# A change to a kernel

A Trainium2 kernel in Tile. Each change is traced through the code before it is run; then its result is given, and at the end why.

## The inputs

From the reference program:

~~~python
D_MODEL = 1024
BATCH = 1
SEQ = 256
DEPTH = 1
HEAD_DIM = 64
N_SWA_HEADS = 8
N_SWA_KV = 2
WINDOW = 128
BLOCK = 128
N_DSA_HEADS = 4
N_IDX_HEADS = 4
IDX_DIM = 64
TOPK_MAX = 256
N_MEM_HEADS = 4
MEM_LEN = 256
N_BRANCH = 3
D_FF = 4 * D_MODEL
ROPE_THETA = 10000.0
EPS = 1e-6
SWA_WIDTH = N_SWA_HEADS * HEAD_DIM
SWA_KV_WIDTH = N_SWA_KV * HEAD_DIM
DSA_WIDTH = N_DSA_HEADS * HEAD_DIM
MEM_WIDTH = N_MEM_HEADS * HEAD_DIM
IN_SPLITS = (SWA_WIDTH, SWA_KV_WIDTH, SWA_KV_WIDTH,
             DSA_WIDTH, HEAD_DIM, HEAD_DIM,
             N_IDX_HEADS * IDX_DIM, IDX_DIM, N_IDX_HEADS,
             MEM_WIDTH, N_BRANCH * D_MODEL)
D_IN = sum(IN_SPLITS)
DEPTH_2 = 2
N_A_LAYERS = DEPTH_2 // 2
N_B_LAYERS = DEPTH_2 - N_A_LAYERS
DN_ALPHA = (2.0 * DEPTH_2) ** 0.25
DN_BETA = (8.0 * DEPTH_2) ** -0.25
LN_EPS = 1e-5
FFN_DIM = int(math.ceil(8 * D_MODEL / 3 / 256)) * 256
SGU_HIDDEN = 4 * D_MODEL
SGU_HALF = SGU_HIDDEN // 2
SGU_GROUPS = 8
SGU_CHUNK = 128
N_HEADS = 16
def setup_inputs(seed=0):
    out = dict(first_inputs(seed))
    for name, value in second_inputs(seed + 1).items():
        if name != "x":
            out[name + "_2"] = value
    return out
def setup_inputs(seed=0):
    import zlib
    import numpy as np
    out = dict(_drawn_inputs(seed))
    spreads = {}
    factors = {'g_mix': 3.291,
     'b_gate': 8.0,
     'sinks': 23.624,
     'g_mem': 8.0,
     'g_mlp': 3.131,
     'g_final': 2.758,
     'rel_table_2': 4.062,
     'sgu_ln_g_2': 8.0,
     'sgu_ln_b_2': 51.02,
     'sgu_b_s_2': 4.737,
     'cmp_b1_2': 22.891}
    for name, (base, spread) in spreads.items():
        noise = np.random.default_rng([zlib.crc32(name.encode()), seed]).standard_normal(out[name].shape)
        drawn = base * np.exp(spread * noise) if base else spread * noise
        out[name] = jnp.asarray(drawn.astype(out[name].dtype))
    for name, factor in factors.items():
        out[name] = (out[name] * factor).astype(out[name].dtype)
    return out
~~~

## The kernel

This version passes the check below. Parts that the changes do not touch are left out, as marked.

~~~python
import math
from contextlib import ExitStack
import numpy as np
import concourse.bass as bass
import concourse.tile as tile
from concourse import mybir
import concourse._compat as _compat
def _quiet(msg, *args, **kwargs):
    pass
_compat.warn_once_per_call_stack = _quiet
_compat.log.warn_once_per_call_stack = _quiet
try:
    bass.log.warn_once_per_call_stack = _quiet
except Exception:
    pass
F32 = mybir.dt.float32
F32R = mybir.dt.float32r
I32 = mybir.dt.int32
AF = mybir.ActivationFunctionType
OP = mybir.AluOpType
AX = mybir.AxisListType
S = 256
D = 1024
KT = 8
EPS = 1e-6
LN_EPS = 1e-5
ALPHA = float(np.float32(4.0 ** 0.25))
BIG = 1e30
REPL = -3e38
class Null:
    def __getattr__(self, n):
        return self
    def __call__(self, *a, **k):
        return self
    def __getitem__(self, i):
        return self
    def __enter__(self):
        return self
    def __exit__(self, *a):
        return False
def flat(t):
    return t.rearrange("p a b -> p (a b)")
# ... lines 43 to 69 left out
class Stream:
    def __init__(self, nc, raw, hi, lo, specs, ahead_dma, ahead_prep):
        self.nc, self.raw, self.hi, self.lo = nc, raw, hi, lo
        self.dry = specs is None
        self.specs = [] if self.dry else specs
        self.i = self.nd = self.np = 0
        self.ad, self.ap = ahead_dma, ahead_prep
        self.r, self.t = {}, {}
    def load(self):
        ap, a, b = self.specs[self.nd]
        r = self.raw.tile([128, a, b], F32, name="wr")
        self.nc.sync.dma_start(r, ap)
        self.r[self.nd] = r
        self.nd += 1
    def prep(self):
# ... lines 85 to 87 left out
        for i in range(2):
            v = r[:, i * a // 2:(i + 1) * a // 2]
            h = self.hi.tile([128, a // 2, b], F32R, name="wh")
            l = self.lo.tile([128, a // 2, b], F32R, name="wl")
# ... lines 92 to 96 left out
    def pump(self):
        if self.dry:
            return
        n = len(self.specs)
        while self.nd < min(n, self.i + self.ad):
            self.load()
        while self.np < min(n, self.i + self.ap):
            self.prep()
    def get(self, w, r0, nk, c0, c1, pump=True):
        if self.dry:
            ap = w[r0:r0 + nk * 128, c0:c1].rearrange("(k p) n -> p k n", p=128)
            self.specs.append((ap, nk, c1 - c0))
            return [(Null(), Null()), (Null(), Null())]
        self.i += 1
        if pump or self.np < self.i:
            self.pump()
        return self.t.pop(self.i - 1)
class Ker:
    def __init__(self, tc, nc, I, C, ccols, out, specs):
        self.tc, self.nc, self.I, self.C, self.cc, self.out, self.specs = tc, nc, I, C, ccols, out, specs
        self.dry = specs is None
    def pool(self, name, bufs=1, **k):
        return Null() if self.dry else self.tc.tile_pool(name=name, bufs=bufs, **k)
    def run(self, stop=None):
        self.stop = stop
        with ExitStack() as es:
            P = lambda n, b=1, **k: es.enter_context(self.pool(n, b, **k))
# ... lines 124 to 133 left out
    def bank(self, tag="u"):
        return self.ps.tile([128, 512], F32, name=tag, tag=tag)
    def big(self, shape, dt=F32):
        return self.bp.tile(shape, dt, name="big", tag="big")
    def med(self, shape, dt=F32):
        return self.mp.tile(shape, dt, name="med", tag="med")
    def t2(self, shape, dt=F32):
        return self.tp.tile(shape, dt, name="t2", tag="t2")
    def small(self, n=1, name="s"):
        return self.sm.tile([128, n], F32, name=f"{name}{n}", tag=f"{name}{n}")
    def new_xT(self):
        return self.big([128, KT, S], F32R), self.big([128, KT, S], F32R)
    def load_cst(self, n, pool):
        a, b = self.cc[n]
        self.c[n] = pool.tile([128, b - a], F32, name="c_" + n)
        self.nc.scalar.dma_start(self.c[n], self.C[:, a:b])
    def cst(self, n):
        return self.c[n]
    def col(self, n, k):
        g, r = self.vec[n]
        return self.vt[g][:, r + k:r + k + 1]
    def dump(self, name, rows):
        if self.stop == name:
            for t in range(2):
                self.nc.sync.dma_start(self.out[0, t * 128:(t + 1) * 128], rows(t))
            return True
    def const(self):
        nc, I = self.nc, self.I
# ... lines 162 to 164 left out
        self.ident = self.cst("ident")
        self.vec, self.vt = {}, []
        for g, names in enumerate((("ln_g_2", "ln_b_2", "g_mix", "g_mem", "g_mlp", "g_final"),
# ... lines 168 to 179 left out
            t = self.cp.tile([128, 128], F32, name=f"vt{g}")
            nc.vector.tensor_copy(t[:, :r], ps[:, :r])
            self.vt.append(t)
    def mm3(self, out, lh, ll, rh, rl, start, stop, **k):
        mm = self.nc.tensor.matmul
        mm(out, lh, rh, start=start, stop=False, **k)
        mm(out, lh, rl, start=False, stop=False, **k)
        mm(out, ll, rh, start=False, stop=stop, **k)
    def up(self, w, xh, xl, ps):
        for f in range(2):
            o = ps[:, f * S:(f + 1) * S]
            fs = slice(f * 128, (f + 1) * 128)
            for k in range(KT):
                wh, wl = w[k // 4]
                self.mm3(o, wh[:, k % 4, fs], wl[:, k % 4, fs], xh[:, k], xl[:, k], k == 0, k == KT - 1)
    def row(self, ws, xh, xl, out, t):
        ts = slice(t * 128, (t + 1) * 128)
        k = 0
        nk = KT // len(ws)
        for wh, wl in ws:
            for i in range(nk):
                self.mm3(out, xh[:, k, ts], xl[:, k, ts], wh[:, i], wl[:, i], k == 0, k == KT - 1)
                k += 1
    def down(self, w, hh, hl, acc, t, first, last):
        ts = slice(t * 128, (t + 1) * 128)
        mm = self.nc.tensor.matmul
        for k, (wh, wl) in enumerate(w):
            st, en = first and k == 0, last and k == 1
            for a, b, s, e in ((hh, wh, st, False), (hh, wl, False, False), (hl, wh, False, en)):
                for n in range(2):
                    mm(acc[t][n], a[:, k, ts], b[:, 0, n * 512:(n + 1) * 512], start=s, stop=e)
    def down_last(self, ws, hs, acc, t):
        ts = slice(t * 128, (t + 1) * 128)
        for n, c0, c1 in ((0, 0, 512), (1, 0, 256), (1, 256, 512)):
            for i, (w, (hh, hl)) in enumerate(zip(ws, hs)):
                for k, (wh, wl) in enumerate(w):
                    ns = slice(n * 512 + c0, n * 512 + c1)
                    self.mm3(acc[t][n][:, c0:c1], hh[:, k, ts], hl[:, k, ts], wh[:, 0, ns], wl[:, 0, ns], False,
                             i == 1 and k == 1, skip_group_check=c0 > 0)
    def split(self, h, l, x):
        self.nc.scalar.copy(h, x)
        self.nc.vector.tensor_sub(l, x, h.bitcast(F32))
    def rsqrt(self, nh):
        nc = self.nc
        y, a = self.small(name="nwy"), self.small(name="nwa")
        nc.vector.tensor_scalar(y.bitcast(I32), nh.bitcast(I32), -0.5, 519526879.0, op0=OP.mult, op1=OP.add)
        for _ in range(3):
            nc.vector.tensor_scalar(a, y, y, nh, op0=OP.mult, op1=OP.mult)
            nc.vector.tensor_scalar(y, a, 1.5, y, op0=OP.add, op1=OP.mult)
        return y
    def rms_rows(self, x, n, part=None):
        nc = self.nc
        mv, nh = self.stats(x, D, part), self.small(name="nh")
        nc.vector.tensor_scalar(nh, mv[:, 0:1], mv[:, 0:1], mv[:, 1:2], op0=OP.mult, op1=OP.add)
        nc.vector.tensor_scalar(nh, nh, -0.5, -0.5 * EPS, op0=OP.mult, op1=OP.add)
        y = self.rsqrt(nh)
        for h in range(2):
            hs = slice(h * 512, (h + 1) * 512)
            nc.vector.tensor_scalar(n[:, hs], x[:, hs], y, None, op0=OP.mult)
    def stats(self, x, width, part=None):
        nc = self.nc
        cuts = [0, 512, 768, 1024] if width == D else list(range(0, width + 1, 512))
        m = len(cuts) - 1
        st, mv = self.small(m * 6, "bst"), self.small(2, "bmv")
        for i, (c0, c1) in enumerate(zip(cuts, cuts[1:])):
            if part:
                part(c0, c1)
            nc.vector.bn_stats(st[:, 6 * i:6 * i + 6], x[:, c0:c1])
        nc.vector.bn_aggr(mv, st)
        return mv
    def ln_rows(self, x, width, part=None):
        nc = self.nc
        mv, nh = self.stats(x, width, part), self.small(name="nh")
        nc.vector.tensor_scalar(nh, mv[:, 1:2], -0.5, -0.5 * LN_EPS, op0=OP.mult, op1=OP.add)
        y = self.rsqrt(nh)
        for c in range(0, width, 512):
            nc.vector.tensor_scalar(x[:, c:c + 512], x[:, c:c + 512], mv[:, 0:1], y, op0=OP.subtract, op1=OP.mult)
# ... lines 257 to 259 left out
        ts = slice(t * 128, (t + 1) * 128)
# ... lines 261 to 296 left out
    def accs(self):
        return [[self.bank("acc") for _ in range(2)] for _ in range(2)]
    def ff(self, x, ups, act, wd, acc, hooks={}):
        nc, W = self.nc, self.W
        xh, xl = x
        n = wd.shape[0] // 256
        m = 2 // len(ups)
        c1 = 256 * m
        def dn(c, pump=True):
            return W.get(wd, c * 256, 2, 0, D, pump)
        nk = KT // m
        ws = [W.get(ups[0], 0, nk, 0, c1)]
        yield
        for u in range(len(ups)):
            for k in range(0, KT, nk):
                if u or k:
                    ws.append(W.get(ups[u], k * 128, nk, 0, c1, False))
        pcs = sum(ws, [])
        np_ = len(pcs) // len(ups)
        rows = []
        for t in range(2):
            ps = self.bank()
            for u in range(len(ups)):
                self.row(pcs[u * np_:(u + 1) * np_], xh, xl, ps[:, u * c1:(u + 1) * c1], t)
            rows.append(ps)
            yield
        W.pump()
        y = [act(ps[:, :c1], ps[:, c1:], 1) for ps in rows]
        q = []
        for c in range(m, n):
            ws = [W.get(w, 0, KT, c * 256, (c + 1) * 256) for w in ups]
            pss = [self.bank() for _ in ups]
            for w, ps in zip(ws, pss):
                self.up(w, xh, xl, ps)
            if c == m:
                for i in range(m):
                    h, l = self.hl()
                    ps = self.bank()
                    for f in range(2):
                        for t in range(2):
                            o = f * S + t * 128
                            nc.tensor.transpose(ps[:, o:o + 128], y[t][:, (2 * i + f) * 128:(2 * i + f + 1) * 128],
                                                self.ident)
                    self.split(flat(h), flat(l), ps)
                    q.append((h, l))
            yv = act(pss[0], pss[-1], 0)
            h, l = self.hl()
            self.split(flat(h), flat(l), yv)
            q.append((h, l))
            if c in hooks:
                hooks[c]()
            if c < n - 1 or len(q) > 2:
                w = dn(c - m)
                h = q.pop(0)
                for t in range(2):
                    self.down(w, *h, acc, t, c == m, False)
# ... lines 353 to 356 left out
        yield
    def relu2(self, p, _, rows):
        nc = self.nc
        r = self.t2([128, 512], F32)
        y = self.t2([128, 512], F32)
        nc.scalar.activation(r, p, AF.Relu)
        nc.vector.tensor_mul(y, r, r)
        return y
    def swiglu(self, p, p3, rows):
        nc = self.nc
        n = 256 if rows else 512
        r = self.t2([128, 512], F32)
        y = self.t2([128, 512], F32)
        nc.scalar.activation(r[:, :n], p, AF.Silu)
        nc.vector.tensor_mul(y[:, :n], p3, r[:, :n])
        return y[:, :n]
    def hl(self):
        return (self.t2([128, 2, S], F32R), self.t2([128, 2, S], F32R))
    def rope_tables(self, p):
        nc, I = self.nc, self.I
        pos = p.tile([128, 2], I32, name="pos")
        nc.scalar.dma_start(pos, I["positions"].rearrange("o (t p) -> p (o t)", p=128))
        posf = p.tile([128, 2], F32, name="posf")
        nc.vector.tensor_copy(posf, pos)
        r = p.tile([128, 2, 32], F32, name="ang")
        q = p.tile([128, 2, 32], F32, name="angq")
        for t in range(2):
            nc.vector.tensor_scalar(r[:, t], self.cst("inv"), posf[:, t:t + 1], None, op0=OP.mult)
        magic = 12582912.0
        nc.vector.tensor_scalar(q, r, 1.0 / (2 * math.pi), magic, op0=OP.mult, op1=OP.add)
        nc.vector.tensor_scalar(q, q, magic, None, op0=OP.subtract)
        c1 = 6.28125
        c2 = float((np.array(2 * math.pi - c1, np.float32).view(np.int32) & ~np.int32(0xfff)).view(np.float32))
        c3 = float(np.float32(2 * math.pi - c1 - c2))
        for c in (c1, c2, c3):
            nc.vector.scalar_tensor_tensor(r, q, -c, r, op0=OP.mult, op1=OP.add)
        pif = 3.1415925
        nc.vector.tensor_scalar(r, r, pif, -pif, op0=OP.min, op1=OP.max)
        cosT = p.tile([128, 2, 64], F32, name="cosT")
        sinT = p.tile([128, 2, 64], F32, name="sinT")
        nc.scalar.activation(sinT[:, :, 32:64], r, AF.Sin)
        nc.scalar.activation(q, r, AF.Abs)
        nc.vector.tensor_scalar(q, q, -1.0, math.pi / 2, op0=OP.mult, op1=OP.add)
        nc.scalar.activation(cosT[:, :, 0:32], q, AF.Sin)
        nc.vector.tensor_copy(cosT[:, :, 32:64], cosT[:, :, 0:32])
        nc.vector.tensor_scalar(sinT[:, :, 0:32], sinT[:, :, 32:64], -1.0, None, op0=OP.mult)
        return cosT, sinT
    def rope(self, P, c0, nh, out, tmp, o0=0, paired=False):
        nc = self.nc
        n = nh * 64
        for t in range(2):
            x = P[:, t, c0:c0 + n].rearrange("p (h d) -> p h d", d=64)
            if paired:
# ... lines 410 to 412 left out
                sub = lambda a, s: a[:, :, :, s]
            else:
                v = lambda a: a[:, t, o0:o0 + n].rearrange("p (h d) -> p h d", d=64)
                bc = lambda a, s: a[:, t, None, s].to_broadcast([128, nh, s.stop - s.start])
                sub = lambda a, s: a[:, :, s]
            o, m = v(out), v(tmp)
            lo, hi = slice(0, 32), slice(32, 64)
            nc.vector.tensor_mul(o, x, bc(self.cosT, slice(0, 64)))
            nc.vector.tensor_mul(sub(m, lo), sub(x, hi), bc(self.sinT, lo))
            nc.vector.tensor_mul(sub(m, hi), sub(x, lo), bc(self.sinT, hi))
            nc.vector.tensor_add(out[:, t, o0:o0 + n], out[:, t, o0:o0 + n], tmp[:, t, o0:o0 + n])
    def pair_T(self, src, dst, scale=1.0):
        ps = self.bank()
        for t in range(2):
            self.nc.tensor.transpose(ps[:, t * 128:(t + 1) * 128], src(t), self.ident)
        self.nc.scalar.activation(dst, ps[:, :S], AF.Copy, scale=scale)
    def rms_T(self, x, t, g, xT):
        n = self.med([128, D])
        self.rms_rows(x, n)
        self.norm_T(n, t, lambda k: self.col(g, k), None, xT)
    def heads(self, H, nk, score, mask, init, nm, den, vop):
        nc = self.nc
        nb = nk // 128
        G = min(H, 8 // nb)
        po = self.bank("acc")
        for h0 in range(0, H, G):
            PT = self.med([128, 8, 128])
            for h in range(h0, h0 + G):
                ps = self.bank("acc")
                score(h, ps[:, :nk])
                e = self.t2([128, 256], F32)
                m = nm[:, h:h + 1]
                if mask is None:
                    nc.vector.tensor_reduce(m, ps[:, :nk], axis=AX.X, op=OP.min)
                    src = ps[:, :nk]
                else:
                    src = self.t2([128, 256], F32)[:, :nk]
                    nc.vector.tensor_tensor_reduce(src, ps[:, :nk], mask(h), 1.0, init(h), op0=OP.add, op1=OP.min,
                                                   accum_out=m)
                nc.scalar.activation(e[:, :nk], src, AF.Exp, bias=m, scale=-1.0, accum_out=den[:, h:h + 1])
                for b in range(nb):
                    i = (h - h0) * nb + b
                    if i % 4 == 0:
                        pt = self.bank("acc")
                    nc.tensor.transpose(pt[:, (i % 4) * 128:(i % 4 + 1) * 128], e[:, b * 128:(b + 1) * 128],
                                        self.ident)
                    if i % 4 == 3:
                        dst = flat(PT[:, i - 3:i + 1])
                        if (i // 4) % 2:
                            nc.vector.tensor_copy(dst, pt)
                        else:
                            nc.scalar.copy(dst, pt)
            for h in range(h0, h0 + G):
                for b in range(nb):
                    nc.tensor.matmul(po[:, h * 64:(h + 1) * 64], PT[:, (h - h0) * nb + b], vop(h, b),
                                     start=b == 0, stop=b == nb - 1)
        return po
    def scale_heads(self, out, po, f, H):
        v = lambda a: a.rearrange("p (h d) -> p h d", d=64)
        self.nc.vector.tensor_mul(v(out), v(po), f[:, :, None].to_broadcast([128, H, 64]))
    def rows_T(self, rows, t, nt, oh, ol, step=1):
        nc = self.nc
        ts = slice(t * 128, (t + 1) * 128)
        for j0 in range(0, nt, 4):
            m = min(4, nt - j0)
            ps = self.bank("acc")
            for j in range(m):
                nc.tensor.transpose(ps[:, j * 128:(j + 1) * 128], rows[:, (j0 + j) * 128:(j0 + j + 1) * 128], self.ident)
            v = ps.rearrange("p (j s) -> p j s", s=128)[:, :m, ::step]
            o = oh[:, j0:j0 + m, ts]
            nc.scalar.copy(o, v)
            nc.vector.tensor_sub(ol[:, j0:j0 + m, ts], v, o.bitcast(F32))
    def proj_out(self, wd, h, acc, hooks={}):
        W = self.W
        n = wd.shape[0] // 256
        dn = lambda c: W.get(wd, c * 256, 2, 0, D)
        hs = h(0)
        for c in range(n - 2):
            w = dn(c)
            nxt = h(c + 1)
            for t in range(2):
                self.down(w, *hs, acc, t, c == 0, False)
            hs = nxt
        hs = [hs, h(n - 1)]
        ws = [dn(n - 2), dn(n - 1)]
        for t in range(2):
            yield
            self.down_last(ws, hs, acc, t)
        yield
    def blocks(self):
        nc, I = self.nc, self.I
        with ExitStack() as es:
            p = es.enter_context(self.pool("b1"))
            self.tp = es.enter_context(self.pool("t2", 4))
            for n in ("swa", "causal", "inv"):
                self.load_cst(n, p)
            R, mgh, mgl = self.mixers(p)
        es = ExitStack()
        with es:
            self.tp = es.enter_context(self.pool("t2", 10))
            self.gp = es.enter_context(self.pool("gp"))
            self.p2 = es.enter_context(self.pool("p2"))
            self.chain(R, mgh, mgl)
    def rms_bound(self, R, acc, g, name, last):
        nc = self.nc
        X = self.big([128, 2, D])
        n = {}
        xT = self.new_xT()
        gB = self.bcast(self.I[g][None, :], "gB") if last else None
        def A(t):
            def part(c0, c1):
                nc.vector.tensor_add(X[:, t, c0:c1], acc[t][c0 // 512][:, c0 % 512:(c1 - 1) % 512 + 1], R[:, t, c0:c1])
            n[t] = self.med([128, D])
            self.rms_rows(X[:, t], n[t], part)
        def B(t):
            self.norm_T(n[t], t, lambda k: self.col(g, k), None, xT)
        def C(t):
            if last:
                nc.vector.scalar_tensor_tensor(X[:, t], n[t], ALPHA, gB, op0=OP.mult, op1=OP.mult)
        return A, B, C, X, xT
    def bcast(self, row, name):
        t = self.gp.tile([128, row.shape[1]], F32, name=name)
        self.nc.scalar.dma_start(t, row.to_broadcast([128, row.shape[1]]))
        return t
    def ln_bound(self, R, acc, layer, i, scale, last=False):
        nc, I = self.nc, self.I
        gB = self.bcast(I["ln_g_2"][layer, i:i + 1], "gB")
        bB = self.bcast(I["ln_b_2"][layer, i:i + 1], "bB")
        r = {}
        X = None if last else self.big([128, 2, D])
        xT = None if last else self.new_xT()
        o = (layer * 3 + i) * KT
        if not last:
            nc.vector.tensor_scalar(bB, bB, ALPHA, None, op0=OP.mult)
        def A(t):
            r[t] = self.med([128, D])
            def part(c0, c1):
                nc.vector.scalar_tensor_tensor(r[t][:, c0:c1], acc[t][c0 // 512][:, c0 % 512:(c1 - 1) % 512 + 1], scale,
                                               R[:, t, c0:c1], op0=OP.mult, op1=OP.add)
            self.ln_rows(r[t], D, part)
        def B(t):
            if last:
                nc.vector.tensor_mul(r[t], r[t], gB)
                nc.vector.tensor_add(r[t], r[t], bB)
                nc.sync.dma_start(self.out[0, t * 128:(t + 1) * 128], r[t])
                return
            self.norm_T(r[t], t, lambda k: self.col("ln_g_2", o + k), lambda k: self.col("ln_b_2", o + k), xT)
        def C(t):
            if last:
                return
            nc.vector.scalar_tensor_tensor(X[:, t], r[t], ALPHA, gB, op0=OP.mult, op1=OP.mult)
            nc.vector.tensor_add(X[:, t], X[:, t], bB)
        return A, B, C, X, xT
    def ffn(self, x, layer, i, acc, hooks={}):
        I = self.I
        return self.ff(x, [I["ffn_w1_2"][layer, i], I["ffn_w3_2"][layer, i]], self.swiglu, I["ffn_w2_2"][layer, i],
                       acc, hooks)
    def chain(self, R, mgh, mgl):
        I = self.I
        acc = self.accs()
        s = self.proj_out(I["w_out"][0], lambda c: (mgh[:, 2 * c:2 * c + 2], mgl[:, 2 * c:2 * c + 2]), acc)
        next(s)
        def step(s, bound, make):
            A, B, C, X, x = bound
            acc = self.accs() if make else None
            nxt = make(x, acc) if make else None
            self.weave(s, A, B, C, nxt)
            return nxt, X, x, acc
        s, X, x, acc = step(s, self.rms_bound(R, acc, "g_mlp", "x1", False), lambda x, acc: self.ff(
            x, [I["w_mlp_in"][0]], self.relu2, I["w_mlp_out"][0], acc))
        if self.dump("x1", lambda t: X[:, t]):
            return
        s, X, x, acc = step(s, self.rms_bound(X, acc, "g_final", "b1", True), lambda x, acc: self.ffn(x, 0, 0, acc))
        if self.dump("ab1", lambda t: X[:, t]):
            return
        s, X, x, acc = step(s, self.ln_bound(X, acc, 0, 0, 0.5), lambda x, acc: self.sgu(x, acc))
        if self.dump("ah0", lambda t: X[:, t]):
            return
        s, X, x, acc = step(s, self.ln_bound(X, acc, 0, 1, 1.0), lambda x, acc: self.ffn(x, 0, 1, acc))
        if self.dump("ah1", lambda t: X[:, t]):
            return
        s, X, x, acc = step(s, self.ln_bound(X, acc, 0, 2, 0.5), lambda x, acc: self.kv_ffn(x, acc))
        if self.dump("ah2", lambda t: X[:, t]):
            return
        s, X, x, acc = step(s, self.ln_bound(X, acc, 1, 0, 0.5), lambda x, acc: self.nsa(x, acc))
        if self.dump("ah3", lambda t: X[:, t]):
            return
        s, X, x, acc = step(s, self.ln_bound(X, acc, 1, 1, 1.0), lambda x, acc: self.ffn(x, 1, 1, acc))
        if self.dump("ah4", lambda t: X[:, t]):
            return
        step(s, self.ln_bound(X, acc, 1, 2, 0.5, True), None)
    def sgu(self, x, acc):
        nc, I, W = self.nc, self.I, self.W
        w_in = I["sgu_w_in_2"][0]
        H = 2048
# ... lines 608 to 610 left out
        for g in range(0, 8, 4):
            ps = self.bank()
            for j in range(4):
                nc.tensor.transpose(ps[:, j * 128:(j + 1) * 128], ws[:, g + j], self.ident)
            nc.vector.tensor_mul(wT[:, g:g + 4], ps.rearrange("p (g t) -> p g t", g=4),
                                 self.cst("tril_t")[:, None, :].to_broadcast([128, 4, 128]))
# ... lines 617 to 619 left out
        def vrow(ws, j, t):
            ps = self.bank()
            self.row(ws, *x, ps, t)
            nc.scalar.activation(v[t][:, j * 512:(j + 1) * 512], ps, AF.Gelu)
        def vw(j):
            c = H + j * 512
            return W.get(w_in, 0, 4, c, c + 512) + W.get(w_in, 512, 4, c, c + 512)
# ... lines 627 to 639 left out
        for i in range(2):
            hs = slice(i * 1024, (i + 1) * 1024)
            gV, bV = self.bcast(I["sgu_ln_g_2"][:, hs], "gB"), self.bcast(I["sgu_ln_b_2"][:, hs], "bB")
            for t in range(2):
                nc.vector.tensor_mul(v[t][:, hs], v[t][:, hs], gV)
                nc.vector.tensor_add(v[t][:, hs], v[t][:, hs], bV)
        u = [self.big([128, KT, S]) for _ in range(2)]
        for c in range(8):
            w = W.get(w_in, 0, KT, c * 256, (c + 1) * 256)
            ps = self.bank()
            self.up(w, *x, ps)
# ... lines 651 to 666 left out
    def toeplitz(self):
        nc, I = self.nc, self.I
        rel = self.p2.tile([32, 16], F32, name="rel")
        nc.scalar.dma_start(rel, I["rel_table_2"])
        self.load_cst("hot", self.p2)
        ps = self.bank()
# ... lines 673 to 676 left out
        scr = self.dp.tile([16, 384], F32, name="scr")
        nc.scalar.dma_start(scr, f)
        out = []
        for i in range(2):
            tp = self.big([128, 8, 256])
            if not self.dry:
                src = bass.AP(tensor=scr.tensor, offset=scr.offset + i * 8 * 384, ap=[[1, 128], [384, 8], [1, 256]])
                nc.scalar.dma_start(tp, src)
            out.append(tp)
        return out
    def kv_ffn(self, x, acc):
        nc, I, W = self.nc, self.I, self.W
        kvw = I["kv_w_2"]
        self.kv = self.big([128, 2, 2, 512])
        kvc = self.med([128, 2, 512])
        kvs = [kvc, self.kv[:, 0], self.kv[:, 1]]
        def row(ws, j, t):
            ps = self.bank()
            self.row(ws, *x, ps, t)
            nc.scalar.copy(kvs[j][:, t], ps)
        def ld(j):
            return W.get(kvw, 0, 4, j * 512, (j + 1) * 512) + W.get(kvw, 512, 4, j * 512, (j + 1) * 512)
# ... lines 699 to 705 left out
        for j in range(1, 3):
            ws = ld(j)
            for t in range(2):
                row(ws, j, t)
        self.kT = self.big([128, 2, 4, S])
        def heads_T(slot, put):
            d = self.med([128, 2, 4, 2, 64])
            for t in range(2):
                src = kvs[slot // 2][:, t, slot % 2 * 256:(slot % 2 + 1) * 256].rearrange("p (g d) -> p g d", g=4)
                nc.vector.tensor_copy(d[:, t], src[:, :, None, :].to_broadcast([128, 4, 2, 64]))
            for a in range(2):
                ps = self.bank()
                for g in range(2):
                    for t in range(2):
                        nc.tensor.transpose(ps[:, g * S + t * 128:g * S + (t + 1) * 128],
                                            d[:, t, 2 * a + g].rearrange("p a b -> p (a b)"), self.ident)
                put(a, ps.rearrange("p (g s) -> p g s", g=2))
        for slot in (2, 4):
            heads_T(slot, lambda a, ps: nc.scalar.copy(self.kT[:, slot // 2 - 1, 2 * a:2 * a + 2], ps))
        pe = self.p2.tile([128, 2, 16], F32, name="pe")
        per = self.med([32, 128])
        nc.scalar.dma_start(per, I["cmp_pe_2"].rearrange("s (j a) d -> (s j) (a d)", a=2))
        ps = self.bank()
        nc.tensor.transpose(ps[:, :32], per, self.ident[:32, :32])
        nc.vector.tensor_copy(flat(pe), ps[:, :32])
        self.w2 = self.p2.tile([128, 2, 2, 64], F32, name="w2")
        self.w2d = self.p2.tile([128, 2, 2, 64], F32, name="w2d")
# ... lines 733 to 737 left out
        for slot in range(2):
            T = self.med([128, 4, S])
            def put(a, ps):
                gs = slice(2 * a, 2 * a + 2)
                nc.scalar.copy(T[:64, gs], ps[:64])
                nc.vector.tensor_copy(T[64:, gs, :S - 1], ps[64:, :, 1:])
            heads_T(slot, put)
            flt = self.med([128, 16, 4, 15])
            if self.dry:
                src = Null()
            else:
                t0 = T[:]
                src = bass.AP(tensor=t0.tensor, offset=t0.offset, ap=[list(t0.ap[0]), [2, 16], [S, 4], [16, 15]])
            pes = pe[:, slot, :, None, None].to_broadcast([128, 16, 4, 15])
            nc.vector.tensor_add(flt, src, pes)
            self.split(fl[0][:, slot], fl[1][:, slot], flt.rearrange("p j g n -> p j (g n)"))
        def compress():
            hid = []
            for s in range(2):
# ... lines 757 to 768 left out
                h = self.p2.tile([128, 2, 60], F32, name=f"hid{s}")
                for f in range(2):
                    nc.scalar.activation(h[:, f], ps[:, f * 60:(f + 1) * 60], AF.Gelu, bias=self.col("cmp_b1_2", 2 * s + f))
                hid.append(h)
            self.kcT = self.p2.tile([128, 60], F32, name="kcT")
            ps = self.bank()
            for f in range(2):
                nc.tensor.matmul(ps[:, :60], self.w2d[:, f].rearrange("p a b -> p (a b)"), hid[0][:, f],
                                 start=f == 0, stop=f == 1)
            nc.vector.tensor_copy(self.kcT, ps[:, :60])
# ... lines 779 to 783 left out
            self.vc = self.p2.tile([128, 4, 4, 64], F32, name="vc")
            nc.vector.memset(self.vc, 0.0)
            ps = self.bank()
            for g in range(4):
                for f in range(2):
                    nc.tensor.matmul(ps[:, g * 64:(g + 1) * 64], hr[:, f, g].rearrange("p a b -> p (a b)"),
                                     self.w2[:, 1, f], start=f == 0, stop=f == 1)
            for r in range(4):
# ... lines 792 to 797 left out
    def nsa(self, x, acc):
        nc, I, W = self.nc, self.I, self.W
        wq = I["nsa_w_qg_2"][0]
        qT = self.big([128, KT, S])
        tp = self.toeplitz()
        ws = W.get(wq, 0, 4, 0, 512)
        yield
        ws = ws + W.get(wq, 512, 4, 0, 512, False)
        rows = []
        for t in range(2):
            ps = self.bank()
            self.row(ws, *x, ps, t)
            r = self.t2([128, 512], F32)
            nc.scalar.copy(r, ps)
            rows.append(r)
            yield
        W.pump()
        def put(f, ps):
            nc.scalar.activation(flat(qT[:, f:f + 2]).rearrange("p (a s) -> p a s", s=128),
                                 ps.rearrange("p (a s) -> p a s", s=128)[:, :, ::-1], AF.Copy, scale=-0.125)
        for c in range(2, 4):
            ws = W.get(wq, 0, KT, c * 256, (c + 1) * 256)
            ps = self.bank()
            self.up(ws, *x, ps)
            put(2 * c, ps)
        for c in range(2):
            ps = self.bank()
            for f in range(2):
                for t in range(2):
                    o = f * S + t * 128
                    nc.tensor.transpose(ps[:, o:o + 128], rows[t][:, (2 * c + f) * 128:(2 * c + f + 1) * 128], self.ident)
            put(2 * c, ps)
        ws = W.get(wq, 0, KT, 1024, 1072)
        gn = self.p2.tile([128, 2, 48], F32, name="gn")
        ga = self.p2.tile([128, 2, 48], F32, name="ga")
        for t in range(2):
            ps = self.bank()
            self.row(ws, *x, ps[:, :48], t)
            nc.scalar.activation(gn[:, t], ps[:, :48], AF.Exp, scale=-1.0)
            ps = self.bank()
            nc.tensor.matmul(ps[:, :48], self.cst("anti"), gn[:, t], start=True, stop=True)
            nc.vector.tensor_copy(ga[:, t], ps[:, :48])
        nc.vector.tensor_scalar(ga, ga, 1.0, None, op0=OP.add)
        nc.vector.reciprocal(ga, ga)
        oh, ol = self.big([128, KT, S], F32R), self.big([128, KT, S], F32R)
        hb = lambda h: slice(64 * (h % 2), 64 * (h % 2) + 64)
        ec = self.p2.tile([128, 16, 32], F32, name="ec")
        nc.vector.memset(ec, 0.0)
        for t in range(2):
            ts = slice(t * 128, (t + 1) * 128)
            nk = (t + 1) * 128
            nn = 15 if t else 7
            c0 = 31 if t else 159
            gt = ga[:, t].rearrange("p (h b) -> p h b", b=3)
            orow = self.med([128, D])
            sc = self.t2([128, 16, 15], F32)
            for e in range(2):
                ps = self.bank("acc")
                for j in range(8):
                    nc.tensor.matmul(ps[:, j * 16:j * 16 + nn], qT[64 * e:64 * e + 64, j, ts],
                                     self.kcT[64 * e:64 * e + 64, (j // 2) * 15:(j // 2) * 15 + nn], start=True, stop=True)
                v = ps[:, :128].rearrange("p (h n) -> p h n", n=16)
                for i in range(2):
                    nc.vector.tensor_add(sc[:, 8 * i + e:8 * i + e + 7:2, :nn], v[:, 4 * i:4 * i + 4, :nn],
                                         tp[i][:, e::2, c0:c0 + 16 * (nn - 1) + 1:16])
            nm, den = self.small(16, "nmc"), self.small(16, "denc")
            nc.vector.tensor_reduce(nm, sc[:, :, :nn], axis=AX.X, op=OP.min)
            nc.vector.tensor_sub(sc[:, :, :nn], sc[:, :, :nn], nm[:, :, None].to_broadcast([128, 16, nn]))
            nc.scalar.activation(ec[:, :, :nn], sc[:, :, :nn], AF.Exp, scale=-1.0)
            nc.vector.tensor_reduce(den, ec[:, :, :nn], axis=AX.X, op=OP.add)
            nc.vector.reciprocal(den, den)
            if t == 0:
                nc.vector.tensor_scalar(den, den, self.cst("rowok"), None, op0=OP.mult)
            nc.vector.tensor_mul(den, den, gt[:, :, 0])
            pt = self.bank("acc")
            for g in range(4):
                nc.tensor.transpose(pt[:, g * 128:(g + 1) * 128], ec[:, 4 * g:4 * g + 4].rearrange("p a b -> p (a b)"), self.ident)
            pc = self.t2([128, 4, 128], F32)
            nc.vector.tensor_copy(flat(pc), pt)
            for i in range(2):
                po = self.bank("acc")
                for g in range(2):
                    nc.tensor.matmul(po[:, g * S:(g + 1) * S], pc[:, 2 * i + g],
                                     self.vc[:, 2 * i + g].rearrange("p a b -> p (a b)"), start=True, stop=True)
                self.scale_heads(orow[:, i * 512:(i + 1) * 512], po, den[:, 8 * i:8 * i + 8], 8)
            for b in range(2):
                kT = self.kT[:, b]
                for i in range(2):
                    nm, den = self.small(8, "nm"), self.small(8, "den")
                    def score(h, out):
                        hh = 8 * i + h
                        nc.tensor.matmul(out, qT[hb(hh), hh // 2, ts], kT[hb(hh), hh // 4, :nk], start=True, stop=True)
                    po = self.heads(8, nk, score, lambda h: tp[i][:, h, 256 - nk:], lambda h: BIG, nm, den,
                                    lambda h, kb: self.kv[:, b, kb, 256 + ((8 * i + h) // 4) * 64:320 + ((8 * i + h) // 4) * 64])
                    rc = self.small(8, "rc")
                    nc.vector.reciprocal(rc, den)
                    nc.vector.tensor_mul(rc, rc, gt[:, 8 * i:8 * i + 8, 1 + b])
                    tmp = self.t2([128, 512], F32)
                    self.scale_heads(tmp, po, rc, 8)
                    os_ = orow[:, i * 512:(i + 1) * 512]
                    nc.vector.tensor_add(os_, os_, tmp)
            self.rows_T(orow, t, KT, oh, ol, -1)
        yield from self.proj_out(I["nsa_w_o_2"][0], lambda c: (oh[:, 2 * c:2 * c + 2], ol[:, 2 * c:2 * c + 2]), acc)
    def mixers(self, p):
        nc, I, W = self.nc, self.I, self.W
        w_in, wm = I["w_in"][0], I["w_mem_kv"][0]
        R = self.big([128, 2, D])
        for t in range(2):
            nc.sync.dma_start(R[:, t], I["x"][0, t * 128:(t + 1) * 128])
        W.pump()
        mem = self.big([128, 2, D])
        for t in range(2):
            nc.scalar.dma_start(mem[:, t], I["mem"][0, t * 128:(t + 1) * 128])
        sink = p.tile([128, 8], F32, name="sink")
        nc.scalar.dma_start(sink, I["sinks"].to_broadcast([128, 8]))
        nsink = p.tile([128, 8], F32, name="nsink")
        nc.vector.tensor_scalar(nsink, sink, -1.0, None, op0=OP.mult)
        x = self.new_xT()
        for t in range(2):
            self.rms_T(R[:, t], t, "g_mix", x)
        self.cosT, self.sinT = self.rope_tables(p)
        def rowproj(w, c0, c1, x, P):
            if c1 - c0 > 256:
                ws = W.get(w, 0, 4, c0, c1) + W.get(w, 512, 4, c0, c1)
            else:
                ws = W.get(w, 0, KT, c0, c1)
            for t in range(2):
                ps = self.bank()
                self.row(ws, *x, ps[:, :c1 - c0], t)
                if t:
                    nc.scalar.copy(P[:, t], ps[:, :c1 - c0])
                else:
                    nc.vector.tensor_copy(P[:, t], ps[:, :c1 - c0])
        gate = {}
        gi = [0]
        def gates(m):
            for _ in range(m):
                j = gi[0]
                if j >= 12:
                    return
                gi[0] += 1
                if j % 4 == 0:
                    gate[j // 4] = self.big([128, 8, S])
                w = W.get(w_in, 0, KT, 1732 + j * 256, 1732 + (j + 1) * 256)
                ps = self.bank()
                self.up(w, *x, ps)
                for f in range(2):
                    nc.scalar.activation(gate[j // 4][:, 2 * (j % 4) + f], ps[:, f * S:(f + 1) * S], AF.Sigmoid,
                                         bias=self.col("b_gate", 2 * j + f))
        PI = self.med([128, 2, 452])
        rowproj(w_in, 1024, 1476, x, PI)
        Ri = self.med([128, 2, 320])
        self.rope(PI, 128, 5, Ri, self.med([128, 2, 320]))
        vd = p.tile([128, 2, 64], F32, name="vd")
        nc.vector.tensor_copy(vd, PI[:, :, 64:128])
        qiT = p.tile([128, 2, S], F32, name="qiT")
        kiT = p.tile([128, S], F32, name="kiT")
        for j in range(2):
            self.pair_T(lambda t: Ri[:, t, j * 128:(j + 1) * 128], qiT[:, j])
        dup = p.tile([128, 2, 2, 64], F32, name="kidup")
        nc.vector.tensor_copy(dup, Ri[:, :, None, 256:320].to_broadcast([128, 2, 2, 64]))
        self.pair_T(lambda t: flat(dup[:, t]), kiT)
        wi = p.tile([128, 2, 4], F32, name="wi")
        nc.vector.tensor_scalar(wi, PI[:, :, 448:452], 1.0 / 16, None, op0=OP.mult)
        isc = p.tile([128, 384], F32, name="isc")
        madd = p.tile([128, 384], F32, name="madd")
        TK = [(0, 0, 128), (1, 128, 256)]
        for t, o, nk in TK:
            os_ = slice(o, o + nk)
            for h in range(4):
                b = 64 * (h % 2)
                ps = self.bank("acc")
                nc.tensor.matmul(ps[:, :nk], qiT[b:b + 64, h // 2, t * 128:(t + 1) * 128], kiT[b:b + 64, :nk],
                                 start=True, stop=True)
                if h == 0:
                    nc.vector.tensor_scalar(isc[:, os_], ps[:, :nk], 0.0, wi[:, t, h:h + 1], op0=OP.max, op1=OP.mult)
                else:
                    rl = self.t2([128, 256], F32)
                    nc.scalar.activation(rl[:, :nk], ps[:, :nk], AF.Relu)
                    nc.vector.scalar_tensor_tensor(isc[:, os_], rl[:, :nk], wi[:, t, h:h + 1], isc[:, os_],
                                                   op0=OP.mult, op1=OP.add)
            nc.vector.tensor_sub(isc[:, os_], isc[:, os_], self.cst("causal")[:, os_])
            for r in range(8):
                m8 = self.small(8, "m")
                nc.vector.max(m8, isc[:, os_])
                nc.vector.match_replace(isc[:, os_], m8, isc[:, os_], REPL)
            nc.vector.tensor_scalar(madd[:, os_], isc[:, os_], -2e38, BIG, op0=OP.is_gt, op1=OP.mult)
            nc.vector.tensor_add(madd[:, os_], madd[:, os_], self.cst("causal")[:, os_])
        kd = p.tile([128, 2, 64], F32, name="kd")
        self.rope(PI, 0, 1, kd, self.med([128, 2, 64]))
        dup2 = p.tile([128, 2, 2, 64], F32, name="kddup")
        nc.vector.tensor_copy(dup2, kd[:, :, None, :].to_broadcast([128, 2, 2, 64]))
        kdT = p.tile([128, S], F32, name="kdT")
        self.pair_T(lambda t: flat(dup2[:, t]), kdT)
        PM = self.med([128, 2, 512])
# ... lines 993 to 995 left out
        ksT = p.tile([128, S], F32, name="ksT")
        self.pair_T(lambda t: Rk[:, t], ksT)
        vs = p.tile([128, 2, 128], F32, name="vs")
# ... lines 999 to 1001 left out
        qdT = p.tile([128, 2, S], F32, name="qdT")
        for j in range(2):
            self.pair_T(lambda t: Rd[:, t, j * 128:(j + 1) * 128], qdT[:, j], -0.125)
        PQ = self.med([128, 2, 512])
        rowproj(w_in, 0, 512, x, PQ)
        Rq = self.med([128, 2, 512])
        self.rope(PQ, 0, 8, Rq, self.med([128, 2, 512]), 0, True)
        qsT = self.med([128, 4, S])
        for j in range(4):
# ... lines 1011 to 1014 left out
        mkT = p.tile([128, 2, S], F32, name="mkT")
        qmT = p.tile([128, 2, S], F32, name="qmT")
        mv = p.tile([128, 2, S], F32, name="mv")
        w = W.get(wm, 0, KT, 0, 256)
        ps = self.bank()
        self.up(w, *m, ps)
        nc.scalar.copy(flat(mkT), ps)
        rowproj(wm, 256, 512, m, mv)
        w = W.get(w_in, 0, KT, 1476, 1732)
        ps = self.bank()
        self.up(w, *x, ps)
        nc.scalar.activation(flat(qmT), ps, AF.Copy, scale=-0.125)
        mg = self.big([128, KT, S])
        sl = lambda t: slice(t * 128, (t + 1) * 128)
        hb = lambda h: slice(64 * (h % 2), 64 * (h % 2) + 64)
        def attend(H, TKs, qk, vop, mask, init, sinks=None):
            nt = H // 2
            oh, ol = self.med([128, nt, S], F32R), self.med([128, nt, S], F32R)
            for t, o, nk in TKs:
                nm, den = self.small(8, "nm"), self.small(8, "den")
                def score(h, out):
                    q, k = qk(h, t)
                    nc.tensor.matmul(out, q, k[:, :nk], start=True, stop=True)
                po = self.heads(H, nk, score, mask and (lambda h: mask[:, o:o + nk]), init, nm, den, vop)
                if sinks is not None:
                    e = self.small(8, "es")
                    nc.vector.tensor_add(e, nm, sinks)
                    nc.scalar.activation(e, e, AF.Exp)
                    nc.vector.tensor_add(den, den, e)
                rc = self.small(8, "rc")
                nc.vector.reciprocal(rc[:, :H], den[:, :H])
                o_rows = self.t2([128, 512], F32)
                self.scale_heads(o_rows[:, :H * 64], po[:, :H * 64], rc[:, :H], H)
                self.rows_T(o_rows, t, nt, oh, ol)
            return oh, ol
        def merge(br, o, nk, wp):
            oh, ol = o
            wp = I[wp][0]
            cw = 2048 // nk
            for c in range(1024 // cw):
                w = W.get(wp, 0, nk, c * cw, (c + 1) * cw)
                for f2 in range(cw // 256):
                    ps = self.bank()
                    for f in range(2):
                        fs = slice((f2 * 2 + f) * 128, (f2 * 2 + f + 1) * 128)
                        for k in range(nk):
                            wh, wl = w[k * 2 // nk]
                            i = k % (nk // 2)
                            self.mm3(ps[:, f * S:(f + 1) * S], wh[:, i, fs], wl[:, i, fs], oh[:, k], ol[:, k],
                                     k == 0, k == nk - 1)
                    ft = c * cw // 128 + f2 * 2
# ... lines 1066 to 1093 left out
_INS = ['x', 'mem', 'positions', 'g_mix', 'w_in', 'b_gate', 'sinks', 'g_mem', 'w_mem_kv', 'w_proj_swa', 'w_proj_dsa',
# ... lines 1095 to 1097 left out
def program(nc, arrays, stop=None):
    aps = {}
    for name, a in arrays.items():
        aps[name] = nc.dram_tensor(f"in_{name}_dram", a.shape, mybir.dt.from_np(a.dtype), kind="ExternalInput").ap()
    out = nc.dram_tensor("out_0_dram", (1, S, D), F32, kind="ExternalOutput").ap()
    _, cols = consts()
    C = aps.pop("consts")
    specs = Ker(Null(), Null(), aps, C, cols, out, None).run(stop)
    with tile.TileContext(nc) as tc:
        Ker(tc, nc, aps, C, cols, out, specs).run(stop)
def kernel(**inputs):
    import concourse.bacc as bacc
    from concourse.bass_utils import run_bass_kernel_spmd
    arrays = {n: np.ascontiguousarray(inputs[n]) for n in _INS}
    arrays["consts"] = consts()[0]
    nc = bacc.Bacc("TRN2", target_bir_lowering=False, num_devices=1)
    program(nc, arrays)
    r = run_bass_kernel_spmd(nc, [{f"in_{n}_dram": a for n, a in arrays.items()}], core_ids=[0])
    return r.results[0]["out_0_dram"]
~~~

## The check

Each version is built for the chip and then run in the instruction-level simulator with its race detector on. The run must end, and the outputs must be finite and agree with the reference within bounds. A version can fail by a data race, a semaphore race, a deadlock, NaN or inf, wrong values, a read of memory that it has not written, or a refusal by the build. The simulator fills memory that was never written with NaN and refuses most reads of bytes that still belong to an earlier tile. Tile gives a tile its slot at its first write; tiles of one tag take their slots in the order in which the code first writes them, while other ready work may be reordered; a deadlock over slots is found when the kernel is built. The race detector takes semaphore waits and drains, with what follows from them, as order. Queue order serves between TensorE's matmuls and transposes, except in the row-tile case below; on another engine it does not order a compute instruction's write after an earlier compute instruction's read, whatever the distance. It also counts as data races, when nothing orders them, two engines on one PSUM bank and 32-partition quadrant, reads included; two matmuls from different row tiles of one tiling mode into one bank and quadrant; and two Pool instructions in which different Q7 cores both read or both write the same 16 partitions, the cores being counted from each operand's start partition. A wait on an engine's compute instruction covers its earlier compute instructions. Most reads of SBUF or PSUM bytes last written under another tensor's name are refused, padding included.

## Change 1, to the kernel above

~~~diff
--- before.py
+++ after.py
@@ -467,6 +467,58 @@
                     nc.tensor.matmul(po[:, h * 64:(h + 1) * 64], PT[:, (h - h0) * nb + b], vop(h, b),
                                      start=b == 0, stop=b == nb - 1)
         return po
+    def attention(self, units, score_bank, pts):
+        nc = self.nc
+        groups = []
+        for u in units:
+            nb = u[0] // 128
+            if groups and groups[-1][0][0] == u[0] and len(groups[-1]) * nb < 4:
+                groups[-1].append(u)
+            else:
+                groups.append([u])
+        es, PTs = {}, {}
+        def front(i):
+            e = es[i] = self.t2([128, 512])
+            for j, (nk, score, mask, init, nm, den, v, out, done) in enumerate(groups[i]):
+                ps = score_bank()
+                score(ps[:, :nk])
+                ej = e[:, j * nk:(j + 1) * nk]
+                if mask is None:
+                    nc.vector.tensor_reduce(nm, ps[:, :nk], axis=AX.X, op=OP.min)
+                    src = ps[:, :nk]
+                else:
+                    nc.vector.tensor_tensor_reduce(ej, ps[:, :nk], mask, 1.0, init, op0=OP.add, op1=OP.min,
+                                                   accum_out=nm)
+                    src = ej
+                nc.scalar.activation(ej, src, AF.Exp, bias=nm, scale=-1.0, accum_out=den)
+        def middle(i):
+            e, pt = es.pop(i), pts[i % 2]
+            n = len(groups[i]) * groups[i][0][0]
+            for c in range(0, n, 128):
+                nc.tensor.transpose(pt[:, c:c + 128], e[:, c:c + 128], self.ident)
+            PT = PTs[i] = self.t2([128, 512])
+            if i % 3 == 0:
+                nc.vector.tensor_copy(PT[:, :n], pt[:, :n])
+            else:
+                nc.scalar.copy(PT[:, :n], pt[:, :n])
+        def back(i):
+            PT = PTs.pop(i)
+            c = 0
+            for nk, score, mask, init, nm, den, v, out, done in groups[i]:
+                nb = nk // 128
+                for b in range(nb):
+                    nc.tensor.matmul(out, PT[:, c:c + 128], v(b), start=b == 0, stop=b == nb - 1)
+                    c += 128
+                if done:
+                    done()
+        n = len(groups)
+        for i in range(n + 3):
+            if i < n:
+                front(i)
+            if 0 <= i - 2 < n:
+                middle(i - 2)
+            if 0 <= i - 3 < n:
+                back(i - 3)
     def scale_heads(self, out, po, f, H):
         v = lambda a: a.rearrange("p (h d) -> p h d", d=64)
         self.nc.vector.tensor_mul(v(out), v(po), f[:, :, None].to_broadcast([128, H, 64]))
@@ -880,22 +932,28 @@
                     nc.tensor.matmul(po[:, g * S:(g + 1) * S], pc[:, 2 * i + g],
                                      self.vc[:, 2 * i + g].rearrange("p a b -> p (a b)"), start=True, stop=True)
                 self.scale_heads(orow[:, i * 512:(i + 1) * 512], po, den[:, 8 * i:8 * i + 8], 8)
+            units = []
             for b in range(2):
-                kT = self.kT[:, b]
                 for i in range(2):
                     nm, den = self.small(8, "nm"), self.small(8, "den")
-                    def score(h, out):
+                    po = acc[i][0]
+                    def done(b=b, i=i, den=den, po=po):
+                        rc = self.small(8, "rc")
+                        nc.vector.reciprocal(rc, den)
+                        nc.vector.tensor_mul(rc, rc, gt[:, 8 * i:8 * i + 8, 1 + b])
+                        tmp = self.t2([128, 512], F32)
+                        self.scale_heads(tmp, po, rc, 8)
+                        os_ = orow[:, i * 512:(i + 1) * 512]
+                        nc.vector.tensor_add(os_, os_, tmp)
+                    for h in range(8):
                         hh = 8 * i + h
-                        nc.tensor.matmul(out, qT[hb(hh), hh // 2, ts], kT[hb(hh), hh // 4, :nk], start=True, stop=True)
-                    po = self.heads(8, nk, score, lambda h: tp[i][:, h, 256 - nk:], lambda h: BIG, nm, den,
-                                    lambda h, kb: self.kv[:, b, kb, 256 + ((8 * i + h) // 4) * 64:320 + ((8 * i + h) // 4) * 64])
-                    rc = self.small(8, "rc")
-                    nc.vector.reciprocal(rc, den)
-                    nc.vector.tensor_mul(rc, rc, gt[:, 8 * i:8 * i + 8, 1 + b])
-                    tmp = self.t2([128, 512], F32)
-                    self.scale_heads(tmp, po, rc, 8)
-                    os_ = orow[:, i * 512:(i + 1) * 512]
-                    nc.vector.tensor_add(os_, os_, tmp)
+                        units.append((
+                            nk, lambda o, hh=hh, b=b: nc.tensor.matmul(
+                                o, qT[hb(hh), hh // 2, ts], self.kT[hb(hh), b, hh // 4, :nk], start=True, stop=True),
+                            tp[i][:, h, 256 - nk:], BIG, nm[:, h:h + 1], den[:, h:h + 1],
+                            lambda kb, hh=hh, b=b: self.kv[:, b, kb, 256 + (hh // 4) * 64:320 + (hh // 4) * 64],
+                            po[:, h * 64:(h + 1) * 64], done if h == 7 else None))
+            self.attention(units, self.bank, (acc[0][1], acc[1][1]))
             self.rows_T(orow, t, KT, oh, ol, -1)
         yield from self.proj_out(I["nsa_w_o_2"][0], lambda c: (oh[:, 2 * c:2 * c + 2], ol[:, 2 * c:2 * c + 2]), acc)
     def mixers(self, p):
~~~

### Trace

1. Hunks in order.
 - Hunk 1 adds `attention`. It groups units, takes `t2` tiles for `e` and `PT` and score banks from `score_bank()`. It transposes into `pts[i % 2]` and runs value matmuls into each unit's `out`.
 - Hunk 2 replaces the `heads` calls in `nsa`. Scores now use `self.bank`, tag "u". `po` becomes `acc[i][0]`, and `pts` is `(acc[0][1], acc[1][1])`. `nm`/`den` are created per `(b, i)`, and `den` is kept in a closure. `self.rows_T(orow, t, KT, oh, ol, -1)` stays after it and still draws tag "acc".

2. Grouping at t = 0. nk = 128 and nb = 1, so `len(groups[-1]) * nb < 4` packs four units. There are 2·2·8 = 32 units, giving 8 groups of 512 columns. At t = 1, nk = 256 and nb = 2, so two units per group and 16 groups, again 512 columns. `e`, `PT` and `pt` are 512 wide, so every index fits.

3. Pipeline trips at t = 0.
 - i = 0: front(0).
 - i = 2: front(2), then middle(0), which writes acc[0][1].
 - i = 3: front(3), middle(1), which writes acc[1][1], and back(0), which writes acc[0][0][:, 0:256].
 - i = 4: front(4), middle(2), back(1). Back(1) ends with h = 7 of (b 0, i 0) and calls `done`.
 - i = 10: only back(7).
 - Every `es.pop(i)` follows its front and every `PTs.pop(i)` its middle. No KeyError, and nothing is read unwritten.

4. Are the closures bound correctly? `hh` and `b` are defaults in the score and value lambdas; `done` binds `b`, `i`, `den` and `po`. `gt`, `orow`, `ts` and `nk` are late bound, but `attention` returns before t advances. `self.kT[hb(hh), b, hh // 4, :nk]` names the same bytes as the removed `kT[hb(hh), hh // 4, :nk]`. Closed.

5. Do the score and softmax instructions obey operand rules? `tensor_tensor_reduce` has one PSUM input and the SBUF mask, with SBUF output `ej`. `activation` then reads `ej` in place with `bias=nm`. Both scalars are [128, 1] SBUF columns. The Tile dependencies order reduce before exp. The score operands both start at partition 64·(hh % 2). Closed.

6. Accumulation flags in `po`. For t = 1, each head does b = 0 with start, then b = 1, before the next head's start. The Trainium skill's PSUM page says a starting matmul clears the written bits of the whole bank in the written quadrants, not the data. Two groups that both start in one bank and quadrant must therefore not be open together. Here one finishes before the next opens on the same queue, so the finished columns keep their data. The (b 1, i) round reuses `po` after `done` has read it; that write-after-read is tracked. Closed.

7. `t2` pressure. The pool has 10 slots in `chain`. Live at once: e(i-2), e(i-1), e(i), PT(i-3), PT(i-2) and `tmp`, so 6. `sc` and `pc` are finished or add two, giving 8. Closed.

8. `nm`/`den` slots. At t = 0 a set spans two groups and back lags by three, so about three sets of `den8` can be live. The bufs of `self.sm` are in the left-out part of `run`, so this is not settled here.

9. How many slots does tag "acc" have? The pool line is in the left-out part of `run`, but printed lines bound it. `bank` takes both tags "u" and "acc" from one pool `self.ps`, with no per-tile bufs, so each tag has the same N slots. A tile [128, 512] F32 is 2 KiB, one bank, and PSUM has 8 banks. So 2N ≤ 8 and N ≤ 4. `accs` keeps four "acc" tiles accumulating at once, since `down` interleaves both t and both n across chunks, so N ≥ 4. Hence N = 4 exactly.

10. When did the four tiles `acc` take slots before the change? `step` creates them by `self.accs()` before `make`, but a slot is assigned at first write. The first write was in `proj_out`, after all of `nsa`'s temporary "acc" banks. Those temporaries were released in turn, so four slots sufficed.

11. When do they take slots now? In t = 0, before `attention`, the compressed part draws "acc" banks (`ps`, `pt`, `po`); each is finished with after its reader, so they free. Then by step 3 acc[0][1], acc[1][1] and acc[0][0] are written. Groups 2 and 3 carry (b 0, i 1), whose `out` is in acc[1][0]; back(2) writes it. All four "acc" slots now belong to the long-lived tiles.

12. Could any of the four be released before `rows_T`? A tile's release depends on all its accessors. All four are written by `down` in `proj_out` (`acc[t][n]`, t and n in 0, 1), then by `down_last`. They are read afterwards by the next bound's A through `acc[t][c0 // 512]`. The t = 1 pass of `attention` accesses them too. None can be released during t = 0.

13. The next "acc" draw: `self.rows_T(orow, 0, KT, oh, ol, -1)` does `ps = self.bank("acc")` for j0 = 0, then transposes into it. This is a fifth tile with four slots held. It waits for the release of one acc tile. That release waits for `proj_out`, whose matmuls read `oh`/`ol`. Those are written in `rows_T` by `nc.scalar.copy(o, v)` and `tensor_sub` from this very `ps`. The wait is a cycle.

14. Can reordering avoid it? Tiles of one tag are first written in code order: the four acc tiles precede `rows_T`'s `ps`. Moving other ready work cannot free a slot, because the missing accessors depend on data from `rows_T`. The t = 1 `ps = self.bank("acc")` of the compressed scores would meet the same block. The cycle does not depend on the schedule.

15. Can something fail before it? The dry pass uses Null objects; `acc` is a real list of lists, and `u[0]` is an integer, so the new code runs. No new SBUF tags appear, and the shapes in `t2` and `small` existed already, so there is no new space demand. The order of `W.get` calls is unchanged, so `specs` match.

16. Weighing. Scores, masks, closures, accumulation and `t2` slots close. The `sm` slots stay unseen. The certain fault is holding all four "acc" slots across `rows_T`, whose own "acc" bank can never be given. The slot deadlock is found at build, before any simulation. Forecast: deadlock.

Verdict before the run: it deadlocks (chance of passing: 3 in 100).

### Result

The version deadlocked.

~~~text
DeadlockException: Deadlock detected!
Tile gB_15080 (needed by I-15081, InstDMACopy from kernel.py::587) is waiting for a slot of tag 'gB' (without tag= or offset=, a tile's tag is its name) of pool 'gp' (bufs=1); all of that tag's slots are held by gB_13183.
Tile bB_15082 (needed by I-15083, InstDMACopy from kernel.py::587) is waiting for a slot of tag 'bB' (without tag= or offset=, a tile's tag is its name) of pool 'gp' (bufs=1); all of that tag's slots are held by bB_13185.
Tile wh_13165 (needed by I-13167, InstTensorCopy from kernel.py::92) is waiting for a slot of tag 'wh' (without tag= or offset=, a tile's tag is its name) of pool 'whi' (bufs=6); all of that tag's slots are held by wh_12314, wh_12318, wh_13097, wh_13101, wh_13131, wh_13135.
Tile wr_13163 (needed by I-13164, InstDMACopy from kernel.py::81) is waiting for a slot of tag 'wr' (without tag= or offset=, a tile's tag is its name) of pool 'raw' (bufs=3); all of that tag's slots are held by wr_12312, wr_13095, wr_13129.
Tile acc_12684 (needed by I-12685, InstMatmult from kernel.py::532) is waiting for a slot of tag 'acc' (without tag= or offset=, a tile's tag is its name) of pool 'ps' (bufs=4); all of that tag's slots are held by acc_11906, acc_11907, acc_11908, acc_11909.
Tile u_12772 (needed by I-12773, InstMatmult from kernel.py::951) is waiting for a slot of tag 'u' (without tag= or offset=, a tile's tag is its name) of pool 'ps' (bufs=4); all of that tag's slots are held by u_12754, u_12758, u_12763, u_12767.
If the tiles on a line above must be live at the same time, raise bufs= for their tag or give some of them another tag.
  line 1172, in kernel: program(nc, arrays)
  line 1164, in program: with tile.TileContext(nc) as tc:
~~~

## Trying a fix

Steps 13 and 14 found this: `acc_12684`, wanted by the matmult at line 532 in `rows_T`, waits behind `acc_11906` to `acc_11909`, the four `accs` tiles. `rows_T` and the t = 1 compressed `ps`, `pt` and `po` need banks outside tag "acc".

~~~diff
--- before.py
+++ after.py
@@ -523,10 +523,10 @@
         v = lambda a: a.rearrange("p (h d) -> p h d", d=64)
         self.nc.vector.tensor_mul(v(out), v(po), f[:, :, None].to_broadcast([128, H, 64]))
-    def rows_T(self, rows, t, nt, oh, ol, step=1):
+    def rows_T(self, rows, t, nt, oh, ol, step=1, tag="acc"):
         nc = self.nc
         ts = slice(t * 128, (t + 1) * 128)
         for j0 in range(0, nt, 4):
             m = min(4, nt - j0)
-            ps = self.bank("acc")
+            ps = self.bank(tag)
             for j in range(m):
                 nc.tensor.transpose(ps[:, j * 128:(j + 1) * 128], rows[:, (j0 + j) * 128:(j0 + j + 1) * 128], self.ident)
@@ -905,5 +905,5 @@
             sc = self.t2([128, 16, 15], F32)
             for e in range(2):
-                ps = self.bank("acc")
+                ps = self.bank()
                 for j in range(8):
                     nc.tensor.matmul(ps[:, j * 16:j * 16 + nn], qT[64 * e:64 * e + 64, j, ts],
@@ -922,5 +922,5 @@
                 nc.vector.tensor_scalar(den, den, self.cst("rowok"), None, op0=OP.mult)
             nc.vector.tensor_mul(den, den, gt[:, :, 0])
-            pt = self.bank("acc")
+            pt = self.bank()
             for g in range(4):
                 nc.tensor.transpose(pt[:, g * 128:(g + 1) * 128], ec[:, 4 * g:4 * g + 4].rearrange("p a b -> p (a b)"), self.ident)
@@ -928,5 +928,5 @@
             nc.vector.tensor_copy(flat(pc), pt)
             for i in range(2):
-                po = self.bank("acc")
+                po = self.bank()
                 for g in range(2):
                     nc.tensor.matmul(po[:, g * S:(g + 1) * S], pc[:, 2 * i + g],
@@ -955,5 +955,5 @@
                             po[:, h * 64:(h + 1) * 64], done if h == 7 else None))
             self.attention(units, self.bank, (acc[0][1], acc[1][1]))
-            self.rows_T(orow, t, KT, oh, ol, -1)
+            self.rows_T(orow, t, KT, oh, ol, -1, "u")
         yield from self.proj_out(I["nsa_w_o_2"][0], lambda c: (oh[:, 2 * c:2 * c + 2], ol[:, 2 * c:2 * c + 2]), acc)
     def mixers(self, p):
~~~

Every temporary bank in the `t` loop of `nsa` now comes from tag "u", whose tiles are released by nearby readers, so only the four accumulators claim "acc" slots. PSUM stays at eight banks, and `mixers` keeps its tag. The added risk is "u" pressure: four slots serve scores, compressed banks and `rows_T` in code order, without a cycle. Up to three `den8` tiles overlap, but the message lists none waiting. A hidden numerical fault remains possible. Chance of passing: 85 in 100.

The patched version passed the check.

The pass confirms that moving these draws to "u" cures the fault: the bank in `rows_T` no longer waits on tiles that need its data. The patched version was not run on a chip. The three compressed-branch hunks were not tested alone. The patch keeps all of change 1; it gives up separate slots, since scores, compressed banks and `rows_T` in `nsa` now share the four of "u".

## Why change 1 failed

Two stated rules of the check decide: Tile gives a tile its slot at its first write, and tiles of one tag are first written in code order. The tile then holds the slot until its last accessor is done, as step 12 used. Before change 1 the accumulators were first written in `proj_out`, after the last temporary "acc" draw of `nsa`, so the temporaries could take the slots in turn.

On a chip. The build stops while the instructions are being ordered, so no program exists and nothing reaches a chip.

The trace in hindsight. Steps 9 to 14 decided it. Step 9 inferred N = 4 with the pool line left out, and the message confirms `bufs=4`. Step 14's block at t = 1 follows from the code; no run showed it alone. Step 8's doubt about the `sm` slots rested on left-out lines; the failing message lists no such tag, and the patched version passed with the same `nm` and `den` lines, so those slots cause no deadlock there.

To carry over. When a change borrows long-lived accumulator tiles as scratch, their slots are taken at that earlier first write; count every later draw of the same tag up to the accumulators' last accessor, and check whether any access to them that is still to come, write or read, depends on such a draw.
